# A change to a kernel

A Trainium2 kernel in raw Bass. Each change is traced through the code before it is run; then its result is given, and at the end why.

## The inputs

From the reference program:

~~~python
D_MODEL = 1024
BATCH = 1
SEQ = 256
DEPTH = 1
HEAD_DIM = 64
SWA_HEADS = 4
SWA_KV_HEADS = 2
SWA_WINDOW = 128
SWA_BLOCK = 128
MOBA_HEADS = 4
MOBA_BLOCK = 256
MOBA_TOPK = 3
MOBA_QCHUNK = 64
DN_HEADS = 4
DN_HEAD_DIM = 128
DN_CONV = 4
DN_CHUNK = 64
D_FF = 2816
FFN_CONV = 3
NORM_EPS = 1e-6
NEG_INF = -1e30
SWA_Q = SWA_HEADS * HEAD_DIM
SWA_KV = SWA_KV_HEADS * HEAD_DIM
MOBA_W = MOBA_HEADS * HEAD_DIM
DN_W = DN_HEADS * DN_HEAD_DIM
MIX_WIDTH = SWA_Q + MOBA_W + DN_W
IN_SPLIT_SIZES = (SWA_Q, SWA_KV, SWA_KV, MOBA_W, MOBA_W, MOBA_W, 3 * DN_W, DN_W, DN_HEADS, DN_HEADS)
IN_WIDTH = SWA_Q + 2 * SWA_KV + 3 * MOBA_W + 4 * DN_W + 2 * DN_HEADS
N_META = 16
CHUNK = 128
PAD = CHUNK - N_META
CONF_WIDTH = D_MODEL
CONF_KERNEL = 31
SSM_INNER = 2 * D_MODEL
SSM_HEAD_DIM = 64
SSM_HEADS = SSM_INNER // SSM_HEAD_DIM
SSM_GROUPS = 4
SSM_STATE = 128
SSM_CONV = 7
XBC_WIDTH = SSM_INNER + 2 * SSM_GROUPS * SSM_STATE
N_BRANCHES = 2
N_EXPERTS = 16
CAPACITY_FACTOR = 2
def setup_inputs(seed=0):
    out = dict(first_inputs(seed))
    for name, value in second_inputs(seed + 1).items():
        if name != "x":
            out[name + "_2"] = value
    return out
def setup_inputs(seed=0):
    import zlib
    import numpy as np
    out = dict(_drawn_inputs(seed))
    spreads = {}
    factors = {'ffn_conv_b': 2.843,
     'w_norm_mix_2': 4.709,
     'b_conf_dw_2': 5.786,
     'conf_ln_g_2': 8.0,
     'conf_ln_b_2': 8.0,
     'b_ssm_conv_2': 5.005,
     'ssm_d_2': 8.0,
     'w_ssm_norm_2': 6.922,
     'w_norm_ffn_2': 6.382,
     'w_norm_final_2': 2.951}
    for name, (base, spread) in spreads.items():
        noise = np.random.default_rng([zlib.crc32(name.encode()), seed]).standard_normal(out[name].shape)
        drawn = base * np.exp(spread * noise) if base else spread * noise
        out[name] = __import__('jax').numpy.asarray(drawn.astype(out[name].dtype))
    for name, factor in factors.items():
        out[name] = (out[name] * factor).astype(out[name].dtype)
    return out
~~~

## The kernel

This version passes the check below. Parts that the changes do not touch are left out, as marked.

~~~python
from contextlib import ExitStack
import concourse.bass as bass
from concourse import mybir
F32 = mybir.dt.float32
ALU = mybir.AluOpType
ACT = mybir.ActivationFunctionType
AX = mybir.AxisListType.X
P = 128
S = 256
META = 16
T = META + S
D = 1024
DC = D // P
PW = 256
# ... lines 15 to 17 left out
NH = 8
DNH = 4
DFF = 2816
FB = DFF // P
SH = 32
SG = 4
# ... lines 24 to 28 left out
SQ = {"x": 0, "qk": 4, "o": 5, "mix": 6, "h": 10, "ffn": 14, "h1": 18, "conf": 22}
# ... lines 30 to 45 left out
for _name, _count in [("w_in", 13), ("w_out", 4), ("w_up", 22), ("mid", 40), ("ssm_out", 8), ("w_out_2", 4)]:
    PANELS[_name] = _n
    _n += _count
PANELS_N = _n
# ... lines 50 to 63 stand in the diff
             "conf_ready": ("bd_ready", 2), "conv6": ("conv_ready", 1), "csig_ready": ("expG_read", 1),
             "dt_copied": ("gate_w", 1), "dt_done": ("ba_done", 1), "dt_exp": ("exps_ready", 2),
             "dt_ln": ("ez_ready", 1), "dt_neg": ("heads_copied", 2), "dt_w": ("kb_ready", 2),
             "dta_ready": ("mixed_ready", 1), "e_ready": ("Y_done", 14), "esig_ready": ("gate_exp", 1),
# ... lines 68 to 72 left out
             "ln_ready": ("silu_ready", 2), "m_ready": ("BT_ready", 14), "mean_done": ("kk_done", 2),
             "mean_read": ("vn1_ready", 1), "merged_ready": ("vtok_ready", 2), "oh_ready": ("oh_ready", 0),
             "oh_turned": ("kq_done", 2), "pads_ready": ("ffn_pad", 1), "parts_squared": ("LT_ready", 2),
# ... lines 76 to 86 stand in the diff
        after = {name: count for name, (_, count) in CONTINUES.items()}
        def ev(name):
            name = CONTINUES[name][0] if name in CONTINUES else name
            if name not in events:
                events[name] = ctx.enter_context(nc.semaphore(name))
            return events[name]
        arena = ctx.enter_context(nc.sbuf_tensor("arena", [P, 53000], F32))
        top = [0]
# ... lines 95 to 107 left out
        G = [psum[:, 4 + b, :] for b in range(4)]
        ident, m_gt, m_lt = cut(P), cut(P), cut(P)
# ... lines 110 to 122 left out
        dense = [cut(11 * PW) for _ in range(2)]
        hT = cut(DC, T)
        def pcol(name, i=0):
            return par[:, PAR[name] + i:PAR[name] + i + 1]
# ... lines 127 to 130 left out
        rs = cut(512)
# ... lines 132 to 141 left out
        bias = cut(NH, S)
# ... lines 143 to 150 left out
        top[0] = mark_at
        ex12 = cut(12 * S)
        attn_end = max(attn_end, top[0], mark_at + 17 * 4 * P)
        top[0] = attn_end
# ... lines 155 to 163 left out
        top[0] = mark_at
# ... lines 165 to 176 left out
        top[0] = mark1
# ... lines 178 to 184 left out
        top[0] = mark1
        cpad = cut(DC, T + 30)
        bcf = cpad.rearrange("p a b -> p (a b)")[:, 0:DC * T].rearrange("p (a b) -> p a b", a=DC)
        cc = cut(DC, T)
# ... lines 189 to 194 stand in the diff
        m_f1 = cut(8, 2 * P)
        m_b1 = cut(8, META + P)
        m_f2 = cut(8, P)
        m_b2 = cut(8, T)
        rbc = cut(2, 8, T)
        xf, xb = cut(3, 512), cut(3, 512)
# ... lines 201 to 203 left out
        mask_f0, mask_b0, d16 = cut(T), cut(META), cut(META)
        mask8 = cut(8)
        ct, nct = cut(2, 64), cut(2, 64)
        c0, nc0 = cut(8), cut(4)
        t16, tb0 = cut(2, META), cut(META)
        dts = cut(3, 2 * SH)
        rrow = cut(T)
        rep16 = cut(8, META)
# ... lines 212 to 225 stand in the diff
        scr = nc.dram_tensor("scr", [4, 2, 8, T], F32).ap()
        top[0] = upper
        ring = [cut(4096) for _ in range(3)]
# ... lines 229 to 244 left out
        top[0] = mark1 + 8192
# ... lines 246 to 248 left out
        top[0] = base_dense + 4096
# ... lines 250 to 264 left out
        copied = [ev(f"pair{k}_copied") for k in range(2)]
# ... lines 266 to 271 left out
        def _(sp):
# ... lines 273 to 275 left out
            def panel(at):
# ... lines 277 to 281 left out
            def panels(at, count):
# ... lines 283 to 287 left out
                base = n[0]
# ... lines 289 to 300 left out
            base = n[0]
# ... lines 302 to 340 left out
        def _(pool):
# ... lines 342 to 346 left out
            g.affine_select(ident, ident, pattern=[[-1, P]], compare_op=ALU.not_equal, fill=1.0,
                            base=0, channel_multiplier=1).then_inc(ev("ident_ready"), 1)
# ... lines 349 to 360 left out
            g.affine_select(bias, bias, pattern=[[0, NH], [-1, S]], compare_op=ALU.is_ge, fill=NEG,
                            base=P, channel_multiplier=1)
# ... lines 363 to 365 left out
            for lv in range(7):
# ... lines 367 to 369 left out
                g.affine_select(up, src, pattern=[[-2 * s, P // (2 * s)], [0, s]], compare_op=ALU.is_ge, fill=0.0,
                                base=0, channel_multiplier=1)
            g.drain()
            for lv in range(7):
                s = 1 << lv
                up = lvl[:, lv, :].rearrange("p (b h r) -> p b h r", h=2, r=s)[:, :, 1, :]
                last = g.affine_select(up, up, pattern=[[2 * s, P // (2 * s)], [0, s]], compare_op=ALU.is_gt, fill=0.0,
# ... lines 377 to 396 left out
        def _(pe):
# ... lines 398 to 435 left out
            def sum_parts(bank, src, chunks, width):
                for c in range(chunks):
                    ins = mm(bank[:, 0:width], ones, src[:, c, 0:width], start=c == 0, stop=c == chunks - 1)
                return ins
# ... lines 440 to 641 left out
            def panel(src):
                k, m = n[0] % 2, n[0] // 2
                pe.wait_ge(slot_loaded[k], 16 * (m + 1))
                pe.wait_ge(copied[k], m)
# ... lines 646 to 651 left out
            def mid_panels(kinds):
                for kind, _ in kinds:
                    if kind == "out":
                        pe.wait_ge(ev("conf_ready"), after["conf_ready"] + 1)
                    panel(cc if kind == "out" else uT)
# ... lines 657 to 688 stand in the diff
                ins.then_inc(ev("xt_done"), 1)
            def ssm_cb(g):
                q = gq[g % 2]
                for ck, lhs in enumerate((q[:, 4, L1], q[:, 4, L2], x0rep[:, 4, :])):
                    pe.wait_ge(ev("x_ready"), after["x_ready"] + 3 * g + ck + 1)
                    ins = mm(G[ck][:, 0:T], lhs, q[:, 5, :], start=True, stop=True)
                ins.then_inc(ev("cb_done"), 1)
            def ssm_y(g):
                pe.wait_ge(ev("m_ready"), after["m_ready"] + g + 1)
                for b in range(4):
# ... lines 699 to 707 left out
                    ins.then_inc(ev("y_done"), 1)
            def ssm_sum(g):
                pe.wait_ge(ev("ysq_ready"), after["ysq_ready"] + g + 1)
                sum_parts(G[3], gq[g % 2], 4, T).then_inc(ev("ssum_done"), 1)
            def out_half(i):
                g, j = SSM_OUT[i]
                k = n[0] % 2
                into = pair[(base + g) % 2]
                pe.wait_ge(slot_loaded[k], 16 * (n[0] // 2 + 1))
                if j == 0:
                    pe.wait_ge(copied[(base + g) % 2], (base + g) // 2 + (g // 2))
                pe.wait_ge(ev("yn_ready"), 2 * j + 2)
                for b in range(2):
                    for c in range(DC):
                        ins = mm(into[:, b, 0:T], slot8[k][:, c, b * P:(b + 1) * P], zT[:, 8 * j + c, :],
# ... lines 723 to 764 stand in the diff
            def turn_part(i):
                pe.wait_ge(ev("hpart_ready"), i + 1)
                if i % 2:
# ... lines 768 to 774 left out
            def logits(first, last):
                pe.wait_ge(ev("hsq_ready"), last // 2)
# ... lines 777 to 894 left out
        def _(act):
# ... lines 896 to 902 left out
            def copy_panels(count, dst):
                base = n[0]
# ... lines 905 to 916 left out
            def sigmoid_ln(tmp, x, name):
                A(tmp, x, ACT.Abs)
                act.drain()
                A(tmp, tmp, ACT.Exp, scale=-1.0)
                act.drain()
                A(tmp, tmp, ACT.Ln, bias=ones[0:tmp.shape[0], 0:1]).then_inc(ev(name + "_ln"), 1)
# ... lines 923 to 926 left out
            def norm_scale(i, bank, width, scale=1.0 / D):
                act.wait_ge(ev("sum_ready"), i)
                A(rs[:, 0:width], bank[:, 0:width], ACT.Ln, scale=scale, bias=eps_t)
                act.drain()
                A(rs[:, 0:width], rs[:, 0:width], ACT.Exp, scale=-0.5).then_inc(ev("rs_ready"), 1)
# ... lines 932 to 1029 left out
            base = n[0]
# ... lines 1031 to 1049 left out
            A(al_col, al_col, ACT.Exp).then_inc(ev("row_exp"), 1)
            act.wait_ge(ev("pads_ready"), after["pads_ready"] + 1)
            def copy_panel(d):
                k, m = n[0] % 2, n[0] // 2
                act.wait_ge(panel_done[k], m + 1)
                A(d, pair[k][:, :, 0:T], ACT.Copy).then_inc(copied[k], 1)
                n[0] += 1
            def copy_mid(kinds):
                for kind, j in kinds:
                    if kind == "xbc":
                        g, b = j // 3, 2 * (j % 3)
# ... lines 1061 to 1069 stand in the diff
            def conf_first_taps(x):
                act.wait_ge(ev("cpad_ready"), x + 1)
                for c in range(4 * x, 4 * x + 4):
                    ins = A(cc[:, c, :], cpad[:, c, 0:T], ACT.Identity, scale=pcol("conf_w", c), bias=pcol("conf_b", c))
                ins.then_inc(ev("ctap_ready"), 1)
            def glu_gate(x):
                return raw_cf[:, 8 * x:8 * x + 8, :].rearrange("p (c h) t -> p c h t", h=2)[:, :, 1, :]
            def arg_exp(tmp, name, count, done):
                act.wait_ge(ev(name + "_arg"), count)
                A(tmp, tmp, ACT.Exp).then_inc(ev(done), 1)
# ... lines 1080 to 1094 stand in the diff
            def own_decays(g):
                act.wait_ge(ev("e_ready"), after["e_ready"] + 2 * g + 1)
                A(m_f1[:, :, 0:P], m_f1[:, :, 0:P], ACT.Exp)
                A(m_b1[:, :, 0:META], m_b1[:, :, 0:META], ACT.Exp)
                act.wait_ge(ev("e_ready"), after["e_ready"] + 2 * g + 2)
                A(m_f2, m_f2, ACT.Exp).then_inc(ev("w_done"), 1)
                if g < 3:
                    act.wait_ge(ev("w_done"), after["w_done"] + g + 1)
                    load_rows(g + 1)
            def z_ln(g):
                sigmoid_ln(zt if g < 3 else zt_last, zT[:, 4 * g:4 * g + 4, :], "z")
            def squares(g):
                act.wait_ge(ev("yz_ready"), g + 1)
                A(gq[g % 2][:, 0:4, :], zT[:, 4 * g:4 * g + 4, :], ACT.Square).then_inc(ev("ysq_ready"), 1)
                act.drain()
                for c in range(4 * g, 4 * g + 4):
                    ins = A(zT[:, c, :], zT[:, c, :], ACT.Copy, scale=pcol("ssm_norm", c))
                ins.then_inc(ev("yn_ready"), 1)
            A(rep16[0:META, :, :], ident[0:META, 0:META].unsqueeze(1).to_broadcast([META, 8, META]), ACT.Copy)
            A(sel, ident[0:64, 0:64].unsqueeze(2).to_broadcast([64, 64, META]), ACT.Copy).then_inc(ev("rep_ready"), 1)
            act.wait_ge(ev("dt_done"), after["dt_done"] + 1)
            A(dtx, G[1][0:64, 0:T], ACT.Identity, bias=dt_col).then_inc(ev("dt_copied"), 1)
            act.wait_ge(ev("dt_neg"), after["dt_neg"] + 1)
# ... lines 1118 to 1206 stand in the diff
            A(rs[:, 0:T], ssum, ACT.Ln, scale=1.0 / (2 * D), bias=eps_t)
            act.drain()
            A(rs[:, 0:T], rs[:, 0:T], ACT.Exp, scale=-0.5).then_inc(ev("rs_ready"), 1)
            for i in range(4):
                act.wait_ge(ev("hpart_ready"), i + 1)
                A(sqm[:, 2 * i:2 * i + 2, :], hT[:, 2 * i:2 * i + 2, 0:META], ACT.Square).then_inc(ev("hsq_ready"), 1)
# ... lines 1213 to 1263 left out
        def _(dve):
            v = nc.vector
            TS, TT, STT, CP = v.tensor_scalar, v.tensor_tensor, v.scalar_tensor_tensor, v.tensor_copy
            MUL, ADD, SUB, MAX = ALU.mult, ALU.add, ALU.subtract, ALU.max
            def sigmoid_arg(tmp, x, name, count=1):
                dve.wait_ge(ev(name + "_ln"), count)
                STT(tmp, x, 0.0, tmp, ALU.min, SUB).then_inc(ev(name + "_arg"), 1)
            v.memset(eps_t, EPS).then_inc(ev("eps_ready"), 1)
            def normed(dst, src, name, width):
                for c in range(DC):
                    ins = STT(dst(c), src(c), pcol(name, c), rs[:, 0:width], MUL, MUL)
                return ins
# ... lines 1276 to 1456 left out
            base = 13 + 4
            with dve.Fori(0, 11) as i:
                for j in range(2):
                    dve.wait_ge(copied[(base + j) % 2], i + ((base + j) // 2 + 1))
                for tap in range(3):
                    for half, dst in enumerate((gx, ux)):
                        for b in range(2):
                            off = FB * half + b
# ... lines 1465 to 1510 left out
            STT(dtr, dtx, 0.0, dtw, MAX, ADD).then_inc(ev("dtr_ready"), 1)
# ... lines 1512 to 1514 left out
            v.tensor_tensor_scan(rrow[0:64, :], full_row, dta, 0.0, MUL, ADD)
            dve.drain()
            TT(rrow[32:64, :], dta[32:64, :], rrow[32:64, :], SUB).then_inc(ev("rows_ready"), 1)
# ... lines 1518 to 1535 stand in the diff
                dve.wait_ge(ev("glu_exp"), after["glu_exp"] + x + 1)
                TT(cpad[:, 4 * x:4 * x + 4, 15:15 + T], glu(x)[:, :, 0, :], glu_t, MUL).then_inc(ev("cpad_ready"), 1)
            def silu(g):
# ... lines 1539 to 1557 stand in the diff
                    v.tensor_reduce(c0[:, 2 * g:2 * g + 2], t16, AX, ADD)
                    dve.drain()
                    TS(tb0, bank[:, T:T + n0], c0[:, 2 * g + 1:2 * g + 2], None, SUB)
                    TS(nc0[:, g:g + 1], c0[:, 2 * g:2 * g + 1], -1.0, None, MUL)
                    dve.drain()
                    STT(w0[:, g, 0:n0], bank[:, 0:n0], c0[:, 2 * g:2 * g + 1], tb0, SUB, ALU.min).then_inc(ev("c0_ready"), 1)
                    dve.drain()
            def scaled(dst, bank, ck, off):
                wt = dts[:, ck, off:off + 8].unsqueeze(2).to_broadcast([P, 8, 64])
# ... lines 1567 to 1577 stand in the diff
                TT(cb_f2, G[1][:, L2], m_le, MUL)
# ... lines 1579 to 1602 stand in the diff
                dve.wait_ge(ev("w_done"), after["w_done"] + g + 1)
                TT(m_b1[:, :, n0:n0 + P], m_f1[:, :, 0:P], over(cb_b1[:, n0:n0 + P], P), MUL)
                TT(m_b1[:, :, 0:n0], m_b1[:, :, 0:n0], over(cb_b1[:, 0:n0], n0), MUL)
# ... lines 1606 to 1611 left out
                dve.nop().then_inc(ev("m_ready"), 1)
            def ssm_out(g):
                for b in range(4):
                    dve.wait_ge(ev("y_done"), after["y_done"] + 4 * g + b + 1)
                    STT(gq[g % 2][:, b, :], gq[g % 2][:, b, :], d_col[:, 4 * g + b:4 * g + b + 1], G[b][:, 0:T], MUL,
                        ADD).then_inc(ev("y_read"), 1)
            def z_silu(g, tmp):
                zg = zT[:, 4 * g:4 * g + 4, :]
                dve.wait_ge(ev("z_exp"), after["z_exp"] + g + 1)
                TT(zg, zg, tmp, MUL)
            def gated(g):
                zg = zT[:, 4 * g:4 * g + 4, :]
                dve.drain()
# ... lines 1625 to 1678 stand in the diff
            TT(ssum, ssum, G[3][:, 0:T], ADD).then_inc(ev("ssum_ready"), 1)
            dve.wait_ge(ev("gsig_ready"), after["gsig_ready"] + 2)
            dve.wait_ge(ev("rs_ready"), 7)
            TT(gts[:, DC:2 * DC, :], gts[:, DC:2 * DC, :], rs[:, 0:T].unsqueeze(1).to_broadcast([P, DC, T]), MUL)
            base = 47 + len(MID)
            last_of = {SSM_OUT[i][0]: base + i for i in range(8)}
            for i in range(4):
                dve.drain()
                at = last_of[i]
                dve.wait_ge(panel_done[at % 2], at // 2 + 1)
                src = pair[(base + i) % 2]
                part = gts[:, DC + 2 * i:DC + 2 * i + 2, :]
                TT(part, part, src[:, :, 0:T], MUL).then_inc(copied[(base + i) % 2], 2)
# ... lines 1692 to 1790 left out
def blocks_of(w, first, last):
    import numpy as np
    w = np.asarray(w)[:, first:last]
    rows, cols = w.shape
    v = w.reshape(rows // P, P, cols // PW, PW).transpose(2, 1, 0, 3)
    return v.reshape(cols // PW, P, (rows // P) * PW)
def laid_out(inputs):
# ... lines 1798 to 1804 left out
    xbc = [block(4096 + P * b) for g in range(SG) for b in (4 * g, 4 * g + 1, 4 * g + 2, 4 * g + 3, 16 + g, 20 + g)]
    conf = [block(h * D + P * c) for c in range(DC) for h in range(2)]
# ... lines 1807 to 1853 left out
~~~

## The check

Each version is built for the chip and then run in the instruction-level simulator with its race detector on. The run must end, and the outputs must be finite and agree with the reference within bounds. A version can fail by a data race, a semaphore race, a deadlock, NaN or inf, wrong values, a read of memory that it has not written, or a refusal by the build. The simulator fills memory that was never written with NaN and refuses most reads of bytes that still belong to an earlier tile.

## Change 1, to the kernel above

~~~diff
--- before.py
+++ after.py
@@ -50,14 +50,16 @@
 def _run(kind, first, last):
     return [(kind, j) for j in range(first, last)]
 MID_OPEN = _run("xbc", 0, 3) + _run("conf", 0, 4)
-MID_A = [_run("z", 0, 2) + _run("xbc", 3, 6) + _run("conf", 4, 8) + _run("z", 2, 3),
-         _run("xbc", 6, 9) + _run("gate", 3, 8) + _run("z", 4, 6),
-         _run("out", 0, 3),
-         []]
-MID_B = [_run("z", 3, 4) + _run("gate", 0, 3),
-         _run("xbc", 9, 12) + _run("z", 6, 8),
-         _run("out", 3, 4)]
-MID = MID_OPEN + MID_A[0] + MID_B[0] + MID_A[1] + MID_B[1] + MID_A[2] + MID_B[2] + MID_A[3]
+MID_A = [_run("xbc", 3, 6) + _run("z", 0, 1),
+         _run("xbc", 6, 9) + _run("z", 2, 3),
+         _run("xbc", 9, 12) + _run("z", 4, 5),
+         _run("gate", 5, 7)]
+MID_B = [_run("z", 1, 2) + _run("conf", 4, 8),
+         _run("z", 3, 4) + _run("gate", 0, 4),
+         _run("z", 5, 8) + _run("gate", 4, 5),
+         _run("gate", 7, 8) + _run("out", 0, 4)]
+MID = MID_OPEN + [panel for g in range(SG) for panel in MID_A[g] + MID_B[g]]
+TAPS = [(0, 14, 12, 36), (8, 20, 12, 49), (8, 20, 12, 49)]
 SSM_OUT = [(0, 0), (1, 0), (0, 1), (1, 1), (2, 0), (2, 1), (3, 0), (3, 1)]
 CONTINUES = {"aff_ready": ("X_ready", 12), "aff_turned": ("PX_done", 12), "c0_ready": ("rn_sum", 4),
              "cb_done": ("bB_done", 2), "centred": ("ba_copied", 1), "conf_conv": ("ba_ready", 1),
@@ -76,11 +78,11 @@
              "pos_turned": ("o_done", 2), "rfin_ready": ("rn_ready", 1), "row_exp": ("ro_ln", 2),
              "rows_ready": ("st1_done", 1), "rst_ready": ("gsum_done", 1), "scattered": ("scattered", 0),
              "sig6": ("ro_ready", 1), "ss_ready": ("q_ready", 1), "ssum_done": ("probsT_done", 6),
-             "tap_ready": ("tok_copied", 4), "w0_ready": ("st1_copied", 1), "w_done": ("dec_read", 2),
-             "x0_ready": ("Y_copied", 14), "x_ready": ("PT_done", 14), "xg_ready": ("u_copied", 2),
-             "xg_turned": ("rhs_ready", 1), "xt_copied": ("XT_ready", 14), "xt_done": ("ro_sum", 2),
-             "y_done": ("scores_done", 2), "y_read": ("ex12_ready", 2), "ysq_ready": ("aT_ready", 2),
-             "z_exp": ("gate_ln", 1)}
+             "ssum_read": ("gate_w", 1), "tap_ready": ("tok_copied", 4), "w0_ready": ("st1_copied", 1),
+             "w_done": ("dec_read", 2), "x0_ready": ("Y_copied", 14), "x_ready": ("PT_done", 14),
+             "xg_ready": ("u_copied", 2), "xg_turned": ("rhs_ready", 1), "xt_copied": ("XT_ready", 14),
+             "xt_done": ("ro_sum", 2), "y_done": ("scores_done", 2), "y_read": ("ex12_ready", 2),
+             "ysq_ready": ("aT_ready", 2), "z_exp": ("gate_ln", 1)}
 def two_blocks(nc, a, out):
     with ExitStack() as ctx:
         events = {}
@@ -189,6 +191,7 @@
         raw_cf = cut(16, T)
         gts = raw_cf
         zT = cut(16, T)
+        xraw_all = arena[:, top[0]:top[0] + 12 * (T + 6)]
         xraw = [cut(6, T + 6) for _ in range(2)]
         gq = [cut(6, T) for _ in range(2)]
         upper = top[0]
@@ -212,14 +215,14 @@
         ssum = cut(T)
         assert top[0] <= 53000
         flat = lambda ap: ap.rearrange("p a b -> p (a b)")
-        x0rep = flat(m_b1)[:, 0:5 * P].rearrange("p (a b) -> p a b", a=5)
-        zt = flat(m_f1)[:, 0:4 * T].rearrange("p (a b) -> p a b", a=4)
-        conf_t = m_b2
+        x0rep = dense[0][:, DC * PW:DC * PW + 5 * P].rearrange("p (a b) -> p a b", a=5)
+        zt = flat(xf)[:, 0:4 * T].rearrange("p (a b) -> p a b", a=4)
+        conf_t = xraw_all[:, 0:DC * T].rearrange("p (a b) -> p a b", a=DC)
         glu_t = cc[:, 4:8, :]
         sel = flat(m_f1)[0:64, 0:64 * META].rearrange("p (a b) -> p a b", a=64)
         dtx, dte, dtw, dta, dtr, eq, full_row = [m_b2[0:64, k, :] for k in range(7)]
         dtrep = flat(m_f2)[0:64, 0:P].rearrange("p (r s) -> p r s", r=8)
-        zt_last = flat(xraw[0])[:, 0:4 * T].rearrange("p (a b) -> p a b", a=4)
+        zt_last = xraw_all[:, DC * T:(DC + 4) * T].rearrange("p (a b) -> p a b", a=4)
         gate_t = sq
         mo = cc
         six = sq.rearrange("p a b -> p (a b)")[:, 0:6 * T].rearrange("p (a b) -> p a b", a=6)
@@ -657,32 +660,33 @@
             n0 = META
             L1, L2 = slice(META, META + P), slice(META + P, T)
             def meta_rows():
+                at = T + n0
                 pe.wait_ge(ev("rows_ready"), after["rows_ready"] + 1)
-                nc.tensor.transpose(G[2][:, 0:64], rrow[0:64, L1], ident[0:64, 0:64])
-                nc.tensor.transpose(G[2][:, 64:128], rrow[0:64, L2], ident[0:64, 0:64])
-                nc.tensor.transpose(G[2][:, 128:192], dtr[:, L1], ident[0:64, 0:64])
-                nc.tensor.transpose(G[2][:, 192:256], dtr[:, L2], ident[0:64, 0:64])
+                nc.tensor.transpose(G[0][:, at:at + 64], rrow[0:64, L1], ident[0:64, 0:64])
+                nc.tensor.transpose(G[0][:, at + 64:at + 128], rrow[0:64, L2], ident[0:64, 0:64])
+                nc.tensor.transpose(G[1][:, at:at + 64], dtr[:, L1], ident[0:64, 0:64])
+                nc.tensor.transpose(G[1][:, at + 64:at + 128], dtr[:, L2], ident[0:64, 0:64])
                 pe.wait_ge(ev("rep_ready"), 2)
-                mm(G[2][:, 256:320], flat(dtrep), ident[0:64, 0:64], start=True, stop=True)
+                mm(G[3][:, at:at + 64], flat(dtrep), ident[0:64, 0:64], start=True, stop=True)
                 r16 = flat(rep16)[0:n0, :]
                 for k, m in enumerate((m_le, m_ge, ident)):
-                    ins = mm(G[2][:, 320 + k * n0:320 + (k + 1) * n0], r16, m[0:n0, 0:n0], start=True, stop=True)
-                ins.then_inc(ev("cols_done"), 1)
+                    mm(G[3][:, at + 64 + k * n0:at + 64 + (k + 1) * n0], r16, m[0:n0, 0:n0], start=True, stop=True)
                 for g, bank in enumerate((G[0], G[1], G[3], G[2])):
-                    if g == 3:
-                        pe.wait_ge(ev("cols_copied"), 1)
                     mm(bank[:, 0:T], flat(sel[:, 8 * g:8 * g + 8, :]), rrow[0:64, :], start=True, stop=True)
-                    mm(bank[:, T:T + n0], flat(sel[:, 32 + 8 * g:40 + 8 * g, :]), rrow[0:64, 0:n0], start=True,
-                       stop=True).then_inc(ev("meta_done"), 1)
-            def ssm_turn(g):
+                    ins = mm(bank[:, T:T + n0], flat(sel[:, 32 + 8 * g:40 + 8 * g, :]), rrow[0:64, 0:n0], start=True, stop=True)
+                ins.then_inc(ev("meta_done"), 1)
+            def turn_x(g):
                 q = gq[g % 2]
                 pe.wait_ge(ev("g6_ready"), after["g6_ready"] + g + 1)
                 if g == 0:
                     pe.wait_ge(ev("w0_ready"), after["w0_ready"] + SG)
+                else:
+                    pe.wait_ge(ev("y_read"), after["y_read"] + 4 * g)
                 for ck, at in ((0, L1), (1, L2)):
                     for b in range(4):
                         ins = nc.tensor.transpose(G[ck][:, b * P:(b + 1) * P], q[:, b, at], ident)
                     ins.then_inc(ev("xt_done"), 1)
+            def turn_x0(g):
                 pe.wait_ge(ev("x0_ready"), after["x0_ready"] + g + 1)
                 for b in range(4):
                     ins = mm(G[2][:, b * P:(b + 1) * P], x0rep[:, b, :], ident, start=True, stop=True)
@@ -723,42 +727,38 @@
                                  start=j == 0 and c == 0, stop=j == 1 and c == DC - 1)
                 ins.then_inc(panel_done[k], 1)
                 n[0] += 1
-            mid_panels(MID_OPEN[0:3])
+            mid_panels(MID_OPEN[0:2])
             meta_rows()
-            mid_panels(MID_OPEN[3:])
+            mid_panels(MID_OPEN[2:])
             for g in range(SG):
-                ssm_turn(g)
                 if g == 3:
-                    base = n[0]
-                    out_half(0)
-                else:
-                    mid_panels(MID_A[g][0:1])
-                if g in (1, 3):
+                    pe.wait_ge(ev("conf_conv"), after["conf_conv"] + 1)
+                    pe.wait_ge(ev("y_read"), after["y_read"] + 4 * g)
+                    sum_parts(G[2], cc, DC, T).then_inc(ev("mean_done"), 1)
+                turn_x(g)
+                mid_panels(MID_A[g][0:1])
+                if g == 3:
                     ssm_sum(g - 1)
+                    pe.wait_ge(ev("mean_read"), after["mean_read"] + 1)
+                turn_x0(g)
+                if g < 3:
+                    mid_panels(MID_A[g][1:2])
+                    if g:
+                        ssm_sum(g - 1)
                 ssm_cb(g)
-                mid_panels(MID_A[g][1:])
-                if g == 1:
-                    pe.wait_ge(ev("conf_conv"), after["conf_conv"] + 1)
-                    sum_parts(G[3], cc, DC, T).then_inc(ev("mean_done"), 1)
-                    pe.wait_ge(ev("mean_read"), after["mean_read"] + 1)
                 if g == 3:
-                    out_half(1)
+                    mid_panels(MID_A[g][1:2])
+                    pe.wait_ge(ev("sq_ready"), SQ["conf"] + 1)
+                    pe.wait_ge(ev("ssum_read"), after["ssum_read"] + 3)
+                    sum_parts(G[3], conf_t, DC, T).then_inc(ev("sum_ready"), 1)
+                    pe.wait_ge(ev("rs_ready"), 6)
+                mid_panels(MID_A[g][2:])
                 ssm_y(g)
-                if g < 3:
-                    mid_panels(MID_B[g][0:2])
-                    if g == 1:
-                        pe.wait_ge(ev("sq_ready"), SQ["conf"] + 1)
-                        pe.wait_ge(ev("y_read"), after["y_read"] + 8)
-                        sum_parts(G[0], conf_t, DC, T).then_inc(ev("sum_ready"), 1)
-                    mid_panels(MID_B[g][2:4])
-                    if g == 1:
-                        ssm_sum(1)
-                    mid_panels(MID_B[g][4:])
-            for i in range(2, 5):
-                out_half(i)
-                if i == 2:
-                    ssm_sum(3)
-            for i in range(5, 8):
+                mid_panels(MID_B[g])
+            base = n[0]
+            out_half(0)
+            ssm_sum(3)
+            for i in range(1, 8):
                 out_half(i)
             pe.wait_ge(ev("merged_ready"), after["merged_ready"] + 4)
             lgT_bank, ms_bank, lg_bank = pair[n[0] % 2][:, 1, :], pair[n[0] % 2][:, 0, :], pair[(n[0] + 1) % 2][:, 0, :]
@@ -1061,9 +1061,10 @@
                         copy_panel(xraw[g % 2][:, b:b + 2, 3:3 + T])
                     else:
                         copy_panel({"conf": raw_cf, "z": zT, "gate": gts, "out": bcf}[kind][:, 2 * j:2 * j + 2, :])
-            def first_taps(g):
+            def first_taps(g, blocks):
                 act.drain()
-                for b, blk in enumerate((4 * g, 4 * g + 1, 4 * g + 2, 4 * g + 3, g + 16, g + 20)):
+                for b in blocks:
+                    blk = 4 * g + b if b < 4 else 12 + g + 4 * (b - 3)
                     ins = A(gq[g % 2][:, b, :], xraw[g % 2][:, b, 0:T], ACT.Identity, scale=pcol("ssm_w", blk),
                             bias=pcol("ssm_b", blk))
                 ins.then_inc(ev("tap_ready"), 1)
@@ -1080,15 +1081,15 @@
             def load_rows(g):
                 act.dma_start(flat(rbc.rearrange("p a b c -> p a (b c)")),
                               scr[g].rearrange("(o a) b c -> o (a b c)", o=1).to_broadcast([P, 2 * 8 * T])).then_inc(ev("rbc_loaded"), 16)
-            def cross_decays(g):
+            def first_rows(g):
                 act.wait_ge(ev("g6_ready"), after["g6_ready"] + g + 1)
                 A(x0rep.rearrange("p b (r s) -> p b r s", r=8),
                   gq[g % 2][:, 0:5, 0:META].unsqueeze(2).to_broadcast([P, 5, 8, META]), ACT.Copy).then_inc(ev("x0_ready"), 1)
+            def cross_forward(g):
                 act.wait_ge(ev("rbc_loaded"), 16 * (g + 1))
-                if g == 2:
-                    act.wait_ge(ev("conf_ready"), after["conf_ready"] + 1)
                 for h in range(8):
                     A(m_f1[:, h, P:2 * P], rbc[:, 0, h, META + P:T], ACT.Exp, bias=nct[:, 0, 8 * g + h:8 * g + h + 1])
+            def cross_backward(g):
                 for h in range(8):
                     A(m_b2[:, h, 0:META + P], rbc[:, 1, h, 0:META + P], ACT.Exp,
                       bias=nct[:, 1, 32 + 8 * g + h:33 + 8 * g + h])
@@ -1118,89 +1119,83 @@
             A(dte, dte, ACT.Exp).then_inc(ev("dt_exp"), 1)
             act.wait_ge(ev("dt_w"), after["dt_w"] + 1)
             A(dtw, dtw, ACT.Ln).then_inc(ev("dt_ln"), 1)
-            copy_mid(MID_OPEN[0:2])
+            copy_mid(MID_OPEN[0:1])
             act.wait_ge(ev("dtr_ready"), 1)
             A(dtrep, dtr[:, 0:META].unsqueeze(1).to_broadcast([64, 8, META]), ACT.Copy).then_inc(ev("rep_ready"), 1)
             act.wait_ge(ev("rows_ready"), after["rows_ready"] + 1)
             for x in range(2):
                 act.dma_start(scr[:, x], rrow[32 * x:32 * x + 32, :]).then_inc(ev("scr_done"), 16)
-            copy_mid(MID_OPEN[2:3])
-            first_taps(0)
+            copy_mid(MID_OPEN[1:2])
+            first_taps(0, range(4))
             act.wait_ge(ev("scr_done"), 32)
             load_rows(0)
-            copy_mid(MID_OPEN[3:5])
+            copy_mid(MID_OPEN[2:3])
+            first_taps(0, range(4, 6))
+            copy_mid(MID_OPEN[3:4])
             act.wait_ge(ev("conv6"), after["conv6"] + 1)
             sigmoid_ln(six, gq[0], "group")
-            copy_mid(MID_OPEN[5:6])
+            copy_mid(MID_OPEN[4:5])
             arg_exp(six, "group", 1, "sig6")
             for g, bank in enumerate((G[0], G[1], G[3], G[2])):
                 act.wait_ge(ev("c0_ready"), after["c0_ready"] + g + 1)
                 A(w0[:, g, META:T], bank[:, META:T], ACT.Exp, bias=nc0[:, g:g + 1])
                 A(w0[:, g, 0:META], w0[:, g, 0:META], ACT.Exp).then_inc(ev("w0_ready"), 1)
-            copy_mid(MID_OPEN[6:7])
-            act.drain()
-            sigmoid_ln(glu_t, glu_gate(0), "glu")
+            copy_mid(MID_OPEN[5:7])
             for g in range(SG):
-                cross_decays(g)
-                if g == 0:
-                    arg_exp(glu_t, "glu", 1, "glu_exp")
-                copy_mid(MID_A[g][0:2])
+                first_rows(g)
                 if g < 2:
-                    conf_first_taps(g)
+                    act.drain()
+                    sigmoid_ln(glu_t, glu_gate(g), "glu")
+                cross_forward(g)
                 if g == 3:
+                    act.wait_ge(ev("centred"), after["centred"] + 1)
+                    A(conf_t, cc, ACT.Square).then_inc(ev("sq_ready"), 1)
+                copy_mid(MID_A[g][0:1])
+                cross_backward(g)
+                own_decays(g)
+                if g < 2:
+                    arg_exp(glu_t, "glu", g + 1, "glu_exp")
+                if g:
+                    squares(g - 1)
+                copy_mid(MID_A[g][1:2])
+                if g < 3:
+                    if g < 2:
+                        conf_first_taps(g)
+                    if g:
+                        act.wait_ge(ev("ssum_done"), after["ssum_done"] + g)
+                    first_taps(g + 1, range(4))
+                    copy_mid(MID_A[g][2:3])
+                    first_taps(g + 1, range(4, 6))
+                    copy_mid(MID_A[g][3:4])
+                    act.wait_ge(ev("conv6"), after["conv6"] + g + 2)
+                    sigmoid_ln(six, gq[(g + 1) % 2], "group")
+                    copy_mid(MID_B[g][0:1])
+                    act.wait_ge(ev("y_done"), after["y_done"] + 4 * g + 4)
+                    z_ln(g)
+                    arg_exp(six, "group", g + 2, "sig6")
+                    copy_mid(MID_B[g][1:3])
+                    arg_exp(zt, "z", g + 1, "z_exp")
+                    copy_mid(MID_B[g][3:])
+                else:
+                    norm_scale(6, G[3], T)
                     z_ln(3)
-                own_decays(g)
-                if g == 3:
+                    act.wait_ge(ev("conf_scaled"), 1)
+                    for c in range(DC):
+                        A(cc[:, c, :], cc[:, c, :], ACT.Identity, bias=pcol("ln_b", c))
+                    act.drain()
+                    sigmoid_ln(conf_t, cc, "conf")
+                    arg_exp(zt_last, "z", 4, "z_exp")
+                    copy_mid(MID_B[g][0:1])
+                    arg_exp(conf_t, "conf", 1, "csig_ready")
                     sigmoid_ln(gate_t, gts[:, 0:DC, :], "gates")
-                    act.wait_ge(ev("z_arg"), 4)
-                    A(zt_last, zt_last, ACT.Exp).then_inc(ev("z_exp"), 1)
+                    squares(3)
+                    copy_mid(MID_B[g][1:2])
                     act.wait_ge(ev("gates_arg"), 1)
                     A(gts[:, 0:DC, :], gate_t, ACT.Exp).then_inc(ev("gsig_ready"), 1)
                     act.drain()
+                    copy_mid(MID_B[g][2:3])
                     sigmoid_ln(gate_t, gts[:, DC:2 * DC, :], "gates")
-                    n[0] += 2
-                else:
-                    at = {0: 5, 1: 3}.get(g)
-                    if at:
-                        copy_mid(MID_A[g][2:at])
-                        first_taps(g + 1)
-                        copy_mid(MID_A[g][at:])
-                    else:
-                        copy_mid(MID_A[g][2:])
-                    act.wait_ge(ev("y_done"), after["y_done"] + 4 * g + 4)
-                    z_ln(g)
-                    if g == 1:
-                        act.wait_ge(ev("centred"), after["centred"] + 1)
-                        A(conf_t, cc, ACT.Square).then_inc(ev("sq_ready"), 1)
-                    copy_mid(MID_B[g][0:1])
-                    if g == 0:
-                        sigmoid_ln(glu_t, glu_gate(1), "glu")
-                    arg_exp(zt, "z", g + 1, "z_exp")
-                    copy_mid(MID_B[g][1:2])
-                    if g == 1:
-                        norm_scale(6, G[0], T)
-                    act.wait_ge(ev("conv6"), after["conv6"] + g + 2)
-                    sigmoid_ln(six, gq[(g + 1) % 2], "group")
-                    squares(g)
-                    if g == 0:
-                        arg_exp(glu_t, "glu", 2, "glu_exp")
-                    if g == 1:
-                        act.wait_ge(ev("conf_scaled"), 1)
-                        for c in range(DC):
-                            A(cc[:, c, :], cc[:, c, :], ACT.Identity, bias=pcol("ln_b", c))
-                        act.drain()
-                    arg_exp(six, "group", g + 2, "sig6")
-                    if g == 1:
-                        sigmoid_ln(conf_t, cc, "conf")
-                    copy_mid(MID_B[g][2:3])
-                    if g == 1:
-                        copy_mid(MID_B[g][3:4])
-                        arg_exp(conf_t, "conf", 1, "csig_ready")
-                        copy_mid(MID_B[g][4:])
-                        first_taps(3)
-                    else:
-                        copy_mid(MID_B[g][3:])
-            squares(3)
+                    copy_mid(MID_B[g][3:])
             act.wait_ge(ev("gates_arg"), 2)
             A(gts[:, DC:2 * DC, :], gate_t, ACT.Exp).then_inc(ev("gsig_ready"), 1)
             act.wait_ge(ev("ssum_ready"), 1)
@@ -1518,18 +1513,23 @@
             bank_of = (G[0], G[1], G[3], G[2])
             n0 = META
             L1, L2 = slice(META, META + P), slice(META + P, T)
-            def conv6(g, taps):
-                for tap in taps:
-                    for b, blk in enumerate((4 * g, 4 * g + 1, 4 * g + 2, 4 * g + 3, g + 16, g + 20)):
-                        STT(gq[g % 2][:, b, :], xraw[g % 2][:, b, tap:tap + T], pcol("ssm_w", blk + 24 * tap),
-                            gq[g % 2][:, b, :], MUL, ADD)
+            def conv6(g, blocks=range(6)):
+                for tap in range(1, 7):
+                    for b in blocks:
+                        blk = 4 * g + b if b < 4 else 12 + g + 4 * (b - 3)
+                        ins = STT(gq[g % 2][:, b, :], xraw[g % 2][:, b, tap:tap + T], pcol("ssm_w", blk + 24 * tap),
+                                  gq[g % 2][:, b, :], MUL, ADD)
                     dve.drain()
-            def conf_taps(x):
-                dve.wait_ge(ev("ctap_ready"), x + 1)
-                for tap in range(1, 31):
-                    for c in range(4 * x, 4 * x + 4):
-                        STT(cc[:, c, :], cpad[:, c, tap:tap + T], pcol("conf_w", tap * DC + c), cc[:, c, :], MUL, ADD)
-                    dve.drain()
+            taps_done = [0]
+            def conf_taps(count):
+                for at in range(taps_done[0], taps_done[0] + count):
+                    x, tap, c = at // 120, 1 + at % 120 // 4, 4 * (at // 120) + at % 4
+                    if at % 120 == 0:
+                        dve.wait_ge(ev("ctap_ready"), x + 1)
+                    STT(cc[:, c, :], cpad[:, c, tap:tap + T], pcol("conf_w", tap * DC + c), cc[:, c, :], MUL, ADD)
+                    if at % 4 == 3:
+                        dve.drain()
+                taps_done[0] += count
             def glu(x):
                 return raw_cf[:, 8 * x:8 * x + 8, :].rearrange("p (c h) t -> p c h t", h=2)
             def glu_mul(x):
@@ -1539,19 +1539,19 @@
                 dve.wait_ge(ev("sig6"), after["sig6"] + g + 1)
                 TT(gq[g % 2], gq[g % 2], six, MUL).then_inc(ev("g6_ready"), 1)
             def meta_tables():
-                dve.wait_ge(ev("cols_done"), 1)
-                CP(dts[:, 1:3, :], G[2][:, 128:256].rearrange("p (a b) -> p a b", a=2))
-                TT(dts[:, 0, :].rearrange("p (a b) -> p a b", a=8), G[2][:, 256:320].rearrange("p (a b) -> p a b", a=8),
+                at = T + n0
+                dve.wait_ge(ev("meta_done"), 1)
+                CP(dts[:, 1:3, :], G[1][:, at:at + 128].rearrange("p (a b) -> p a b", a=2))
+                TT(dts[:, 0, :].rearrange("p (a b) -> p a b", a=8), G[3][:, at:at + 64].rearrange("p (a b) -> p a b", a=8),
                    mask8.unsqueeze(1).to_broadcast([P, 8, 8]), MUL)
-                cols = G[2][:, 0:128].rearrange("p (a b) -> p a b", a=2)
+                cols = G[0][:, at:at + 128].rearrange("p (a b) -> p a b", a=2)
                 CP(ct, cols)
                 TS(nct, cols, -1.0, None, MUL)
-                CP(mask_f0[:, 0:n0], G[2][:, 320:320 + n0])
-                CP(mask_b0, G[2][:, 320 + n0:320 + 2 * n0])
-                CP(d16, G[2][:, 320 + 2 * n0:320 + 3 * n0]).then_inc(ev("cols_copied"), 1)
+                CP(mask_f0[:, 0:n0], G[3][:, at + 64:at + 64 + n0])
+                CP(mask_b0, G[3][:, at + 64 + n0:at + 64 + 2 * n0])
+                CP(d16, G[3][:, at + 64 + 2 * n0:at + 64 + 3 * n0])
                 dve.drain()
                 for g, bank in enumerate(bank_of):
-                    dve.wait_ge(ev("meta_done"), g + 1)
                     TT(t16[:, 0, :], bank[:, 0:n0], d16, MUL)
                     TT(t16[:, 1, :], bank[:, T:T + n0], d16, MUL)
                     dve.drain()
@@ -1567,11 +1567,22 @@
                 return TT(dst[:, ck, :].rearrange("p (h c) -> p h c", h=8), bank.rearrange("p (h c) -> p h c", h=8), wt, MUL)
             def over(row, width):
                 return row.unsqueeze(1).to_broadcast([P, 8, width])
-            def ssm_in(g):
-                for at, ck in enumerate((1, 2, 0)):
-                    dve.wait_ge(ev("xt_done"), after["xt_done"] + 3 * g + at + 1)
-                    scaled(xf, G[at], ck, 8 * g)
-                    scaled(xb, G[at], ck, 32 + 8 * g).then_inc(ev("x_ready"), 1)
+            def ssm_x(g, at):
+                ck = (1, 2, 0)[at]
+                dve.wait_ge(ev("xt_done"), after["xt_done"] + 3 * g + at + 1)
+                scaled(xf, G[at], ck, 8 * g)
+                scaled(xb, G[at], ck, 32 + 8 * g).then_inc(ev("x_ready"), 1)
+            def ssm_e(g):
+                dve.wait_ge(ev("rbc_loaded"), 16 * (g + 1))
+                col = lambda ck, off, width: ct[:, ck, off + 8 * g:off + 8 * g + 8].unsqueeze(2).to_broadcast([P, 8, width])
+                TT(m_f1[:, :, 0:P], rbc[:, 0, :, L1], col(0, 0, P), SUB)
+                TT(m_b1, rbc[:, 1, :, 0:n0 + P], col(0, 32, n0 + P), SUB)
+                TT(m_f2, rbc[:, 0, :, L2], col(1, 0, P), SUB)
+                TT(m_b2[:, :, L2], rbc[:, 1, :, L2], col(1, 32, P), SUB)
+                dve.drain()
+                TT(m_f1[:, :, 0:P], m_f1[:, :, 0:P], m_b1[:, :, n0:n0 + P], ALU.min).then_inc(ev("e_ready"), 1)
+                TT(m_f2, m_f2, m_b2[:, :, L2], ALU.min).then_inc(ev("e_ready"), 1)
+            def ssm_cbm(g):
                 dve.wait_ge(ev("cb_done"), after["cb_done"] + g + 1)
                 TT(cb_f1, G[0][:, n0:T], mask_f, MUL)
                 TT(cb_b1, G[0][:, 0:n0 + P], mask_b[:, P:], MUL)
@@ -1579,24 +1590,17 @@
                 TT(cb_b2, G[1][:, 0:T], mask_b, MUL)
                 TT(cb_f0, G[2][:, 0:T], mask_f0, MUL)
                 TT(cb_b0, G[2][:, 0:n0], mask_b0, MUL)
-                if g:
-                    dve.wait_ge(ev("ssum_done"), after["ssum_done"] + g)
-                    if g == 1:
-                        CP(ssum, G[3][:, 0:T])
-                    else:
-                        TT(ssum, ssum, G[3][:, 0:T], ADD)
-                dve.wait_ge(ev("rbc_loaded"), 16 * (g + 1))
+            def add_sum(g):
+                dve.wait_ge(ev("ssum_done"), after["ssum_done"] + g + 1)
                 if g == 0:
-                    sigmoid_arg(glu_t, glu(0)[:, :, 1, :], "glu", 1)
-                    glu_mul(0)
-                col = lambda ck, off, width: ct[:, ck, off + 8 * g:off + 8 * g + 8].unsqueeze(2).to_broadcast([P, 8, width])
-                TT(m_f1[:, :, 0:P], rbc[:, 0, :, L1], col(0, 0, P), SUB)
-                TT(m_b1, rbc[:, 1, :, 0:n0 + P], col(0, 32, n0 + P), SUB)
-                TT(m_f2, rbc[:, 0, :, L2], col(1, 0, P), SUB)
-                TT(m_b2[:, :, L2], rbc[:, 1, :, L2], col(1, 32, P), SUB)
-                dve.drain()
-                TT(m_f1[:, :, 0:P], m_f1[:, :, 0:P], m_b1[:, :, n0:n0 + P], ALU.min).then_inc(ev("e_ready"), 1)
-                TT(m_f2, m_f2, m_b2[:, :, L2], ALU.min).then_inc(ev("e_ready"), 1)
+                    CP(ssum, G[3][:, 0:T]).then_inc(ev("ssum_read"), 1)
+                else:
+                    TT(ssum, ssum, G[3][:, 0:T], ADD).then_inc(ev("ssum_read"), 1)
+            def centre():
+                dve.wait_ge(ev("mean_done"), after["mean_done"] + 1)
+                TS(rs[:, 0:T], G[2][:, 0:T], 1.0 / D, None, MUL).then_inc(ev("mean_read"), 1)
+                dve.drain()
+                TT(cc, cc, rs[:, 0:T].unsqueeze(1).to_broadcast([P, DC, T]), SUB).then_inc(ev("centred"), 1)
             def ssm_m(g):
                 TT(m_f0, w0[:, g, :], cb_f0, MUL)
                 TT(m_b0, w0[:, g, 0:n0], cb_b0, MUL)
@@ -1625,54 +1629,63 @@
                 TT(zg, zg, gq[g % 2][:, 0:4, :], MUL).then_inc(ev("yz_ready"), 1)
             dve.wait_ge(ev("pads_ready"), after["pads_ready"] + 1)
             dve.wait_ge(ev("tap_ready"), after["tap_ready"] + 1)
-            conv6(0, range(1, 7))
+            conv6(0, range(4))
+            dve.wait_ge(ev("tap_ready"), after["tap_ready"] + 2)
+            conv6(0, range(4, 6))
             dve.nop().then_inc(ev("conv6"), 1)
             meta_tables()
             sigmoid_arg(six, gq[0], "group", 1)
             silu(0)
             for g in range(SG):
-                ssm_in(g)
+                ssm_x(g, 0)
+                ssm_x(g, 1)
+                if g == 3:
+                    centre()
+                ssm_e(g)
+                if g == 3:
+                    add_sum(g - 1)
+                ssm_x(g, 2)
                 if g < 2:
-                    conf_taps(g)
-                if g == 1:
-                    dve.nop().then_inc(ev("conf_conv"), 1)
-                if g == 3:
-                    sigmoid_arg(zt_last, zT[:, 12:16, :], "z", 4)
-                    sigmoid_arg(gate_t, gts[:, 0:DC, :], "gates", 1)
+                    sigmoid_arg(glu_t, glu(g)[:, :, 1, :], "glu", g + 1)
+                if g < 3:
+                    conf_taps(TAPS[g][0])
+                if g < 2:
+                    glu_mul(g)
+                if g in (1, 2):
+                    add_sum(g - 1)
+                ssm_cbm(g)
                 ssm_m(g)
                 if g == 3:
-                    z_silu(3, zt_last)
-                    ssm_out(3)
-                    gated(3)
                     break
-                if g == 1:
-                    dve.wait_ge(ev("mean_done"), after["mean_done"] + 1)
-                    TS(rs[:, 0:T], G[3][:, 0:T], 1.0 / D, None, MUL).then_inc(ev("mean_read"), 1)
-                    dve.drain()
-                    TT(cc, cc, rs[:, 0:T].unsqueeze(1).to_broadcast([P, DC, T]), SUB).then_inc(ev("centred"), 1)
-                dve.wait_ge(ev("tap_ready"), after["tap_ready"] + g + 2)
-                conv6(g + 1, range(1, 4))
+                dve.wait_ge(ev("tap_ready"), after["tap_ready"] + 2 * g + 4)
+                conv6(g + 1)
+                dve.nop().then_inc(ev("conv6"), 1)
                 ssm_out(g)
+                conf_taps(TAPS[g][1])
+                sigmoid_arg(six, gq[(g + 1) % 2], "group", g + 2)
+                conf_taps(TAPS[g][2])
+                silu(g + 1)
                 sigmoid_arg(zt, zT[:, 4 * g:4 * g + 4, :], "z", g + 1)
-                conv6(g + 1, range(4, 7))
-                dve.nop().then_inc(ev("conv6"), 1)
+                conf_taps(TAPS[g][3])
+                if g == 2:
+                    assert taps_done[0] == 240
+                    dve.nop().then_inc(ev("conf_conv"), 1)
                 z_silu(g, zt)
                 gated(g)
-                if g == 0:
-                    sigmoid_arg(glu_t, glu(1)[:, :, 1, :], "glu", 2)
-                if g == 1:
-                    dve.wait_ge(ev("rs_ready"), 6)
-                    dve.drain()
-                    normed(lambda c: cc[:, c, :], lambda c: cc[:, c, :], "ln_g", T).then_inc(ev("conf_scaled"), 1)
-                sigmoid_arg(six, gq[(g + 1) % 2], "group", g + 2)
-                if g == 0:
-                    glu_mul(1)
-                silu(g + 1)
-                if g == 1:
-                    sigmoid_arg(conf_t, cc, "conf")
-                    dve.wait_ge(ev("csig_ready"), after["csig_ready"] + 1)
-                    TT(cc, cc, conf_t, MUL).then_inc(ev("conf_ready"), 1)
+            dve.wait_ge(ev("rs_ready"), 6)
+            dve.drain()
+            normed(lambda c: cc[:, c, :], lambda c: cc[:, c, :], "ln_g", T).then_inc(ev("conf_scaled"), 1)
+            sigmoid_arg(zt_last, zT[:, 12:16, :], "z", 4)
+            ssm_out(3)
+            z_silu(3, zt_last)
+            gated(3)
+            sigmoid_arg(conf_t, cc, "conf")
+            dve.wait_ge(ev("csig_ready"), after["csig_ready"] + 1)
+            TT(cc, cc, conf_t, MUL).then_inc(ev("conf_ready"), 1)
+            sigmoid_arg(gate_t, gts[:, 0:DC, :], "gates", 1)
             sigmoid_arg(gate_t, gts[:, DC:2 * DC, :], "gates", 2)
+            for last in (45 + len(MID), 46 + len(MID)):
+                dve.wait_ge(copied[last % 2], last // 2 + 1)
             dve.wait_ge(ev("gsig_ready"), after["gsig_ready"] + 1)
             TT(bcf, bcf, gts[:, 0:DC, :], MUL)
             dve.wait_ge(ev("ssum_done"), after["ssum_done"] + SG)
~~~

### Trace

1. Hunks in order.
- MID tables: panel order regrouped, `TAPS` added.
- `CONTINUES`: `ssum_read` added on `gate_w`.
- Buffers: `xraw_all`; `x0rep` moves to the tail of `dense[0]`; `zt` to `xf`; `conf_t` to the xraw area, and `zt_last` to another part of it.
- PE: `meta_rows` columns move from G[2] to G[0], G[1] and G[3], with one `meta_done`; `turn_x`/`turn_x0` split; main loop reordered.
- ACT: `first_taps` in two pieces; decay helpers split; main loop reordered, so copies, `z_ln`, `squares` and the norms move.
- DVE: `conv6` by blocks; `conf_taps` by count; `ssm_x`, `ssm_e`, `ssm_cbm`, `add_sum` and `centre` split out; loop and tail reordered.

2. Panel counts. Open 7; groups 4+5, 4+5, 4+4, 2+5. The sum is 7+9+9+8+7 = 40, matching `("mid", 40)`. PE issues open [0:2], [2:], then A[0:1], A[1:2], A[2:], B. ACT copies the same sequence: A[0:1], A[1:2], A[2:3], A[3:4], B[0:1], B[1:3], B[3:]; at g=3 there are two A copies and five B copies. Orders agree.

3. `meta_rows` columns. `at` = 272. G[0] and G[1] use 272..399; G[3] uses 272..335 and 336..383, inside 512. Does a later `start=True` into columns 0:272 destroy them? The Trainium skill's PSUM page says `first_mm` clears bits, not data, so the columns stay. The single `meta_done` on the last matmul covers the earlier ones, since matmuls complete in program order (TensorE page). The DVE reads all precede `c0_ready`, and `turn_x(0)` waits `w0_ready` + 4. Closed.

4. `x0rep`: columns 2048..2687 of a 2816-column slot. An 8-chunk panel takes 2048. The definition of `slot8` is left out, so no finding rests there. Reuse: `first_rows(g+1)` waits `g6_ready` g+2, issued by DVE after `ssm_cbm(g)` waited `cb_done`, the last PE read.

5. xraw area: 12×262 = 3144 columns. `conf_t` takes 0..2047 and `zt_last` 2048..3071. `conf_t` is first written after `centred`, and DVE ran `conv6(3)` with drains before that.

6. `zt` in `xf`: `z_ln(g)` waits `y_done` 4g+4, so PE has finished reading `xf`; DVE rewrites `xf` in `ssm_x(g+1,0)`, after `z_silu(g)` read `zt`. Closed.

7. Taps. g=0: 0+14+12+36 = 62; g=1: +89 = 151; g=2: +89 = 240, as asserted. Index 120 falls in the last call at g=1 (102..150) and waits `ctap_ready` 2. Before that, `glu_mul(1)` has given `cpad_ready` 2, and ACT runs `conf_first_taps(1)`. A channel's next tap is always past an `at % 4 == 3` drain, even where 14 splits a tap. `tap_ready` counts two per group, so waits 1, 2, 4, 6, 8 fit.

8. `ssum_read` shares `("gate_w", 1)` with `dt_copied`. Values: 1, then 2 from `dt_copied`, then 3, 4, 5 from the three `add_sum` calls. PE's wait at 1+3 = 4 is thus met after `add_sum(1)`, one short. Can PE overwrite G[3] before `add_sum(2)` reads it? `ssm_cb(3)`, issued first, waits `x_ready` 3·3+3, incremented by `ssm_x(3,2)`, which follows `add_sum(2)` on strict-FIFO DVE. The miscount is real, but that wait covers it.

9. Cycle at g=3. PE: `conf_conv`, mean into G[2], `turn_x`, gate5, `ssm_sum(2)`. DVE: `ssm_x(3,0)`, `ssm_x(3,1)`, `centre`, `ssm_e(3)`. ACT: rows, forward, `centred`, copy gate5, backward, decays, `squares(2)`. Then `add_sum(2)`, `ssm_x(3,2)` after `turn_x0`, cb, gate6, the conf sum in G[3], `rs_ready` 6, y. `norm_scale(6, G[3], T)` reads G[3] before `ssm_y(3)` is released by `rs_ready`. `conf_ready` for the out panels needs only gate7's copy, `csig_ready` and DVE steps already supplied. No cycle found.

10. gq reuse: `first_taps(g+1)` for g = 1, 2 waits `ssum_done` + g, after `ssm_sum(g-1)` read the squares in the same buffer. Closed.

11. ACT reads of its own recent writes. The code's style is explicit: `first_taps` opens with `act.drain()`, `sigmoid_ln(glu_t, ...)` is preceded by `act.drain()`, and every stage inside `sigmoid_ln` is separated by one. Where is the drain before `z_ln(g)`? New order:
`copy_mid(MID_B[g][0:1])`
`act.wait_ge(ev("y_done"), after["y_done"] + 4 * g + 4)`
`z_ln(g)`
At g=0, MID_B[0][0] is ("z", 1): `copy_panel` writes `zT[:, 2:4, :]` and increments `copied[k]`. Then `sigmoid_ln(zt, zT[:, 0:4, :], "z")` starts with `A(tmp, x, ACT.Abs)`, reading blocks 2 and 3. No drain stands between them.

12. Does the `y_done` wait order them? PE issues `ssm_y(0)` before the panel of z1 (`ssm_y(g)` then `mid_panels(MID_B[g])`), so `y_done` at 4 precedes even the `panel_done` on which the copy waited. It says nothing of the copy's completion. ACT never waits on `copied`, nor does `z_ln`. The ACT queue is FIFO, but the ScalarE page says back-to-back ACTIVATEs overlap by about 93 ns, and the raw programming rules call same-engine waits often required. The VectorE page describes a ScalarE output read stale by the next operation without a semaphore.

13. Other trips: g=1 copies ("z", 3) into `zT[:, 6:8]` and reads 4:8; g=2 copies ("z", 5) into `zT[:, 10:12]` and reads 8:12. All three trips have the pair. In the old order z0 and z1 were first in MID_A[0], with `first_taps(1)`'s drain before `z_ln(0)`; z3 was copied in MID_B[0], a group before its use. So those reads were separated. At g=3, z6 and z7 were copied in g=2 and drains follow, so that trip is clean.

14. Body of `A` is left out. Explicit drains between its calls would be idle if it drained by itself, and `copy_panel` shows none.

15. Other same-queue pairs: gates 0..3 and gate7 are copied well before, with `act.drain()` in `sigmoid_ln` or `squares` between; `conf_t` is preceded by a drain; `squares` drains before scaling `zT`. These hold.

16. Ranking: the undrained copy of z1 followed by the Abs read occurs at g=0 on every schedule, ahead of the harmless `ssum_read` miscount. No deadlock or space fault, and no other count fault, was found. The forecast is that the race detector will report an unordered write and read of `zT` on ACT.

Verdict before the run: it fails with a data race (chance of passing: 12 in 100).

### Result

The version failed with a data race.

~~~text
RaceCondition: Single-core race (core 0)
READ(arena) without proper synchronization with prior op WRITE(arena) which is DVE instruction #510, but this READ is only synchronized with DVE instructions through #504.
Prior Instruction I-8013 : DVE TensorTensor out=[dt.float32@arena_set+49485:[[53000, 128], [1, 272]]] in=[dt.float32@psum_set+3072:[[4096, 128], [1, 272]], dt.float32@arena_set+51149:[[53000, 128], [1, 272]]] op=AluOpType.mult 
Current Instruction I-8015 : DVE TensorTensor out=[dt.float32@arena_set+49773:[[53000, 128], [1, 272]]] in=[dt.float32@arena_set+50061:[[53000, 128], [1, 272]], dt.float32@arena_set+49485:[[53000, 128], [1, 272]]] op=AluOpType.mult 
~~~

## Trying a fix

I-8013 writes 272 columns at arena 49485 from PSUM 3072 = 6 * 512, bank G[2]: `TT(cb_f0, G[2][:, 0:T], mask_f0, MUL)`. I-8015 reads 49485: `TT(m_f0, w0[:, g, :], cb_f0, MUL)`. One DVE instruction, the `cb_b0` product, lies between. The old `ssm_in` drained after the cb products, before its `ALU.min` pair; the split puts that drain in `ssm_e`, ahead of `ssm_cbm(g)`, so `ssm_m(g)` follows undrained. The repair must complete every cb write before `ssm_m`; a drain ending `ssm_cbm` serves all four groups. The same slip stands on ACT, as step 11 found: `copy_mid(MID_B[g][0:1])` writes blocks of `zT` that `z_ln(g)` reads at once, so a drain goes there too.

~~~diff
--- before.py
+++ after.py
@@ -1172,4 +1172,5 @@
                     copy_mid(MID_B[g][0:1])
                     act.wait_ge(ev("y_done"), after["y_done"] + 4 * g + 4)
+                    act.drain()
                     z_ln(g)
                     arg_exp(six, "group", g + 2, "sig6")
@@ -1591,4 +1592,5 @@
                 TT(cb_f0, G[2][:, 0:T], mask_f0, MUL)
                 TT(cb_b0, G[2][:, 0:n0], mask_b0, MUL)
+                dve.drain()
             def add_sum(g):
                 dve.wait_ge(ev("ssum_done"), after["ssum_done"] + g + 1)
~~~

The DVE drain completes all six cb products before `ssm_m` reads them, and the ACT drain completes the z copy before the Abs. Neither changes a count, a buffer or the order of waits, so no deadlock can come from them. The remaining risk is a fault hidden so far: the left-out definition of `slot8` beside `x0rep`, or later ACT lines that rested on the removed `n[0] += 2`. The printed orders otherwise hold, so a pass is likelier. Chance of passing: 77 in 100.

The patched version passed the check.

The pass confirms the DVE drain as the cure: it completes the cb products before `ssm_m`. The ACT drain closes the pair of step 11, but no run tested it alone, and the patched version was not run on a chip. In the printed lines neither pair has, between its write and its read, a drain or a wait that covers the write; for the ACT pair this rests on the left-out body of `A` as well. The risks named over left-out lines did not show.

## Why change 1 failed

The rule, from the message and the programming rules on same-engine waits: a DVE read of an earlier DVE result needs synchronization, since queue order is not completion. Before the change, the drain inside `ssm_in` gave it. Harm on a chip is unclear: the VectorE page measured stale reads with nothing between two operations and says one intervening operation removed them. One stands here.

The trace in hindsight. The failure was forecast, but from a wrong cause: steps 11 to 13 decided it on the undrained `copy_panel` and `z_ln` pair on ACT. Step 16 is false: "the race detector will report an unordered write and read of `zT` on ACT"; it reported DVE reading `cb_f0`. Step 9 followed DVE's group 3 without testing `ssm_cbm` into `ssm_m`, and step 15 checked no DVE pair there. Step 12's "ScalarE output read stale" is, on the VectorE page, an accumulator output used as the next `scale`. Step 14 rested on the left-out body of `A`.

Two steps miscounted columns, without effect on the verdict. In step 3 `at` is `T + n0` = 272 + 16 = 288, not 272, so the columns are 288..415 in G[0] and G[1] and 288..399 in G[3], still inside 512 and clear of the `T:T + n0` columns. In step 5 `T` is 272, so the xraw area is 12×278 = 3336 columns, `conf_t` takes 0..2175 and `zt_last` 2176..3263, which still fit.

The `zT` gap is likely a second fault: the patched version drains before `z_ln(g)`, but no run shows the detector on that gap alone. The passing run fits step 8's miscount being harmless.

To carry over. When a helper holding a drain is split or moved on one engine, list every producer and consumer that the drain used to separate, here the cb products and `ssm_m`, and check each pair on every engine before settling on one fault.
